# Extra narrow matmuls into unused dbank columns ahead of the C query, branch and output projections on the tensor engine

A Trainium2 kernel in raw Bass, reviewed for correctness before it was run.

## The reference

~~~python
import math
import jax, jax.numpy as jnp
from jax import lax
import numpy as np
D_MODEL = 1024
BATCH = 1
SEQ = 512
DEPTH = 2
DEC_BATCH = 1
DEC_SEQ = 64
PAST_LEN = 256
CHUNK = 64
QBLK = 128
HEAD_DIM = 64
N_HEADS = D_MODEL // 128
BRANCH_W = N_HEADS * HEAD_DIM
N_BRANCH = 3
N_IDX = 4
IDX_DIM = 64
TOPK_MAX = 256
ROT_DIM = HEAD_DIM // 4
ROPE_THETA = 500000.0
D_FF = ((8 * D_MODEL // 3 + 255) // 256) * 256
CONV_W = 3
FORGET_BIAS = 2.0
EPS = 1e-6
NEG = -1e30
IN_SIZES = (BRANCH_W, HEAD_DIM, HEAD_DIM, N_IDX * IDX_DIM, IDX_DIM, N_IDX,
            BRANCH_W, BRANCH_W, BRANCH_W,
            BRANCH_W, BRANCH_W, BRANCH_W, N_HEADS)
IN_W = sum(IN_SIZES)
kernel_name = 'hybrid_stream_encoder_dsa_stickbreak_fox_step'
def rmsnorm(x, g):
    xf = x.astype(jnp.float32)
    y = xf * lax.rsqrt(jnp.mean(xf * xf, axis=-1, keepdims=True) + EPS)
    return (y * g.astype(jnp.float32)).astype(x.dtype)
def rope(x, pos):
    half = ROT_DIM // 2
    freq = ROPE_THETA ** (-jnp.arange(half, dtype=jnp.float32) / half)
    ang = pos.astype(jnp.float32)[:, None] * freq[None, :]
    shape = (1, pos.shape[0]) + (1,) * (x.ndim - 3) + (half,)
    cos = jnp.cos(ang).reshape(shape)
    sin = jnp.sin(ang).reshape(shape)
    xr = x[..., :ROT_DIM].astype(jnp.float32)
    x1, x2 = xr[..., :half], xr[..., half:]
    rot = jnp.concatenate([x1 * cos - x2 * sin, x2 * cos + x1 * sin], axis=-1).astype(x.dtype)
    return jnp.concatenate([rot, x[..., ROT_DIM:]], axis=-1)
def sweep_queries(fn, q_pos, *q_arrays):
    T = q_pos.shape[0]
    if T <= QBLK:
        return fn(q_pos, *q_arrays)
    nb = T // QBLK
    def split(a):
        return jnp.moveaxis(a.reshape((a.shape[0], nb, QBLK) + a.shape[2:]), 1, 0)
    out = lax.map(lambda args: fn(*args), (q_pos.reshape(nb, QBLK),) + tuple(split(a) for a in q_arrays))
    out = jnp.moveaxis(out, 0, 1)
    return out.reshape((out.shape[0], T) + out.shape[3:])
def dsa_block(q_pos, q, qi, wi, k, v, ki, k_pos, topk):
    f32 = jnp.float32
    dots = jnp.einsum('bqhd,bkd->bqhk', qi.astype(f32), ki.astype(f32)) * IDX_DIM ** -0.5
    score = jnp.einsum('bqhk,bqh->bqk', jax.nn.relu(dots), wi.astype(f32))
    adm = (k_pos[None, :] // CHUNK) <= (q_pos[:, None] // CHUNK)
    score = jnp.where(adm[None], score, NEG)
    top_val, top_idx = lax.top_k(score, topk)
    valid = top_val > 0.5 * NEG
    gather = jax.vmap(lambda rows, idx: rows[idx])
    kg = gather(k, top_idx).astype(f32)
    vg = gather(v, top_idx).astype(f32)
    s = jnp.einsum('bqhd,bqkd->bhqk', q.astype(f32), kg) * HEAD_DIM ** -0.5
    s = jnp.where(valid[:, None], s, NEG)
    p = jax.nn.softmax(s, axis=-1)
    return jnp.einsum('bhqk,bqkd->bqhd', p, vg).astype(q.dtype)
def sb_block(q_pos, q, k, v, k_pos):
    f32 = jnp.float32
    z = jnp.einsum('bqhd,bkhd->bhqk', q.astype(f32), k.astype(f32)) * HEAD_DIM ** -0.5
    strict = k_pos[None, :] < q_pos[:, None]
    la = jnp.where(strict, jax.nn.log_sigmoid(-z), 0.0)
    after = lax.cumsum(la, axis=3, reverse=True) - la
    a = jnp.where(strict, jnp.exp(jax.nn.log_sigmoid(z) + after), 0.0)
    return jnp.einsum('bhqk,bkhd->bqhd', a, v.astype(f32)).astype(q.dtype)
def fox_block(q_pos, q, fq, k, v, fk, k_pos):
    f32 = jnp.float32
    s = jnp.einsum('bqhd,bkhd->bhqk', q.astype(f32), k.astype(f32)) * HEAD_DIM ** -0.5
    s = s + jnp.moveaxis(fq, 1, 2)[:, :, :, None] - jnp.moveaxis(fk, 1, 2)[:, :, None, :]
    causal = k_pos[None, :] <= q_pos[:, None]
    p = jax.nn.softmax(jnp.where(causal, s, NEG), axis=-1)
    return jnp.einsum('bhqk,bkhd->bqhd', p, v.astype(f32)).astype(q.dtype)
def token_mix(xn, past, w_in, b_f, w_branch, w_gate, w_out):
    B, T, _ = xn.shape
    L = T if past is None else past[0].shape[1] + T
    pos = jnp.arange(L - T, L)
    points = np.cumsum(IN_SIZES)[:-1].tolist()
    (a_q, a_k, a_v, i_q, i_k, i_w, b_q, b_k, b_v, c_q, c_k, c_v, c_f) = jnp.split(xn @ w_in, points, axis=-1)
    heads = lambda t: t.reshape(B, T, N_HEADS, HEAD_DIM)
    a_q = rope(heads(a_q), pos)
    a_k = rope(a_k, pos)
    i_q = rope(i_q.reshape(B, T, N_IDX, IDX_DIM), pos)
    i_k = rope(i_k, pos)
    i_w = i_w * N_IDX ** -0.5
    b_q, b_k, b_v = heads(b_q), heads(b_k), heads(b_v)
    c_q, c_k, c_v = heads(c_q), heads(c_k), heads(c_v)
    c_logf = jax.nn.log_sigmoid(c_f.astype(jnp.float32) + b_f.astype(jnp.float32))
    new_rows = (a_k, a_v, i_k, b_k, b_v, c_k, c_v, c_logf)
    if past is None:
        ka, va, kia, kb, vb, kc, vc, logf = new_rows
    else:
        ka, va, kia, kb, vb, kc, vc, logf = (jnp.concatenate([p_, n_], axis=1) for p_, n_ in zip(past, new_rows))
    k_pos = jnp.arange(L)
    topk = max(1, min(TOPK_MAX, L // 4))
    fk = jnp.cumsum(logf.astype(jnp.float32), axis=1)
    fq = fk[:, L - T:]
    o_a = sweep_queries(lambda qp, q, qi, wi: dsa_block(qp, q, qi, wi, ka, va, kia, k_pos, topk), pos, a_q, i_q, i_w)
    o_b = sweep_queries(lambda qp, q: sb_block(qp, q, kb, vb, k_pos), pos, b_q)
    o_c = sweep_queries(lambda qp, q, f: fox_block(qp, q, f, kc, vc, fk, k_pos), pos, c_q, fq)
    o = jnp.stack([o_a, o_b, o_c], axis=2).reshape(B, T, N_BRANCH, BRANCH_W)
    branch = jnp.einsum('btnw,nwd->btnd', o, w_branch)
    gate = jax.nn.sigmoid((xn @ w_gate).reshape(B, T, N_BRANCH, D_MODEL))
    return jnp.einsum('btnd,btnd->btd', gate, branch) @ w_out, new_rows
def conv_ffn(xn, conv_past, w_up, conv_w, conv_b, w_down):
    T = xn.shape[1]
    h = xn @ w_up
    hp = jnp.concatenate([conv_past.astype(h.dtype), h], axis=1)
    hc = conv_b + conv_w[0] * hp[:, 0:T]
    for i in range(1, CONV_W):
        hc = hc + conv_w[i] * hp[:, i:i + T]
    g, u = jnp.split(hc, 2, axis=-1)
    return (jax.nn.silu(g) * u) @ w_down, hp[:, -(CONV_W - 1):]
def trunk(x, past, norm_mix, w_in, b_f, w_branch, w_gate, w_out, norm_ffn, w_up, conv_w, conv_b, w_down, norm_final):
    per_layer = []
    for l in range(DEPTH):
        lp = None if past is None else tuple(c[l] for c in past[:-1])
        m, rows = token_mix(rmsnorm(x, norm_mix[l]), lp, w_in[l], b_f[l], w_branch[l], w_gate[l], w_out[l])
        x = x + m
        if past is None:
            conv_past = jnp.zeros((x.shape[0], CONV_W - 1, 2 * D_FF), x.dtype)
        else:
            conv_past = past[-1][l]
        f, conv_state = conv_ffn(rmsnorm(x, norm_ffn[l]), conv_past, w_up[l], conv_w[l], conv_b[l], w_down[l])
        x = x + f
        per_layer.append(rows + (conv_state,))
    new_state = tuple(jnp.stack(s, axis=0) for s in zip(*per_layer))
    return rmsnorm(x, norm_final), new_state
def setup_inputs(seed: int = 0) -> dict:
    key = jax.random.key(seed)
    ks = jax.random.split(key, 24)
    f32 = jnp.float32
    nrm = lambda k, shape, scale=1.0: scale * jax.random.normal(k, shape, f32)
    F2 = 2 * D_FF
    return {
        'x_prompt': nrm(ks[0], (BATCH, SEQ, D_MODEL)),
        'x_sample': nrm(ks[1], (DEC_BATCH, DEC_SEQ, D_MODEL)),
        'cache_a_k': nrm(ks[2], (DEPTH, DEC_BATCH, PAST_LEN, HEAD_DIM)),
        'cache_a_v': nrm(ks[3], (DEPTH, DEC_BATCH, PAST_LEN, HEAD_DIM)),
        'cache_a_idx_k': nrm(ks[4], (DEPTH, DEC_BATCH, PAST_LEN, IDX_DIM)),
        'cache_b_k': nrm(ks[5], (DEPTH, DEC_BATCH, PAST_LEN, N_HEADS, HEAD_DIM)),
        'cache_b_v': nrm(ks[6], (DEPTH, DEC_BATCH, PAST_LEN, N_HEADS, HEAD_DIM)),
        'cache_c_k': nrm(ks[7], (DEPTH, DEC_BATCH, PAST_LEN, N_HEADS, HEAD_DIM)),
        'cache_c_v': nrm(ks[8], (DEPTH, DEC_BATCH, PAST_LEN, N_HEADS, HEAD_DIM)),
        'cache_c_logf': jax.nn.log_sigmoid(FORGET_BIAS + nrm(ks[9], (DEPTH, DEC_BATCH, PAST_LEN, N_HEADS))),
        'state_ffn_conv': nrm(ks[10], (DEPTH, DEC_BATCH, CONV_W - 1, F2)),
        'norm_mix': 1.0 + nrm(ks[11], (DEPTH, D_MODEL), 0.02),
        'w_in': nrm(ks[12], (DEPTH, D_MODEL, IN_W), D_MODEL ** -0.5),
        'b_f': FORGET_BIAS + nrm(ks[13], (DEPTH, N_HEADS), 0.5),
        'w_branch': nrm(ks[14], (DEPTH, N_BRANCH, BRANCH_W, D_MODEL), BRANCH_W ** -0.5),
        'w_gate': nrm(ks[15], (DEPTH, D_MODEL, N_BRANCH * D_MODEL), D_MODEL ** -0.5),
        'w_out': nrm(ks[16], (DEPTH, D_MODEL, D_MODEL), D_MODEL ** -0.5),
        'norm_ffn': 1.0 + nrm(ks[17], (DEPTH, D_MODEL), 0.02),
        'w_up': nrm(ks[18], (DEPTH, D_MODEL, F2), D_MODEL ** -0.5),
        'conv_w': nrm(ks[19], (DEPTH, CONV_W, F2), CONV_W ** -0.5),
        'conv_b': nrm(ks[20], (DEPTH, F2), 0.02),
        'w_down': nrm(ks[21], (DEPTH, D_FF, D_MODEL), D_FF ** -0.5),
        'norm_final': 1.0 + nrm(ks[22], (D_MODEL,), 0.02),
    }
def reference(x_prompt, x_sample, cache_a_k, cache_a_v, cache_a_idx_k, cache_b_k, cache_b_v, cache_c_k, cache_c_v,
              cache_c_logf, state_ffn_conv, norm_mix, w_in, b_f, w_branch, w_gate, w_out, norm_ffn, w_up, conv_w,
              conv_b, w_down, norm_final):
    weights = (norm_mix, w_in, b_f, w_branch, w_gate, w_out, norm_ffn, w_up, conv_w, conv_b, w_down, norm_final)
    y_prompt, (p_a_k, p_a_v, p_a_idx_k, p_b_k, p_b_v, p_c_k, p_c_v, p_c_logf, p_ffn_conv) = trunk(x_prompt, None, *weights)
    past = (cache_a_k, cache_a_v, cache_a_idx_k, cache_b_k, cache_b_v, cache_c_k, cache_c_v, cache_c_logf, state_ffn_conv)
    y_sample, (s_a_k, s_a_v, s_a_idx_k, s_b_k, s_b_v, s_c_k, s_c_v, s_c_logf, s_ffn_conv) = trunk(x_sample, past, *weights)
    return (y_prompt, y_sample, p_a_k, p_a_v, p_a_idx_k, p_b_k, p_b_v, p_c_k, p_c_v, p_c_logf, p_ffn_conv,
            s_a_k, s_a_v, s_a_idx_k, s_b_k, s_b_v, s_c_k, s_c_v, s_c_logf, s_ffn_conv)
_drawn_inputs = setup_inputs
def setup_inputs(seed=0):
    import zlib
    import numpy as np
    out = dict(_drawn_inputs(seed))
    spreads = {}
    factors = {}
    for name, (base, spread) in spreads.items():
        noise = np.random.default_rng([zlib.crc32(name.encode()), seed]).standard_normal(out[name].shape)
        drawn = base * np.exp(spread * noise) if base else spread * noise
        out[name] = __import__('jax').numpy.asarray(drawn.astype(out[name].dtype))
    for name, factor in factors.items():
        out[name] = (out[name] * factor).astype(out[name].dtype)
    return out
~~~

## The kernel before

This version passed the check below.

Parts that the change does not touch are left out, as marked.

~~~python
from contextlib import ExitStack
import concourse.bass as bass
from concourse import mybir
F32 = mybir.dt.float32
F32R = mybir.dt.float32r
BF16 = mybir.dt.bfloat16
ALU = mybir.AluOpType
ACT = mybir.ActivationFunctionType
AX_X = mybir.AxisListType.X
P = 128
D_MODEL = 1024
KD = D_MODEL // P
LAYERS = 2
TP = 512
TS = 64
T = TP + TS
HALF = T // 2
PAST = 256
KEYS = T + PAST
HD = 64
HEADS = 8
IDX_HEADS = 4
D_FF = 2816
FT = D_FF // P
FH = FT // 2
CONV = 3
EPS = 1e-6
NEG = -1e30
TAKEN = -3e38
TOPK_P = 128
TOPK_S = 80
ROT = 16
SMALL = HD + IDX_HEADS + HEADS
QT = TP // P
U_KI, U_IQ, U_SMALL = 0, 1, 3
B, C, A = 0, 1, 2
U_Q = {B: 4, C: 28, A: 52}
U_V = {B: 8, C: 32}
U_K = {B: 12, C: 36}
U_G = {B: 16, C: 40, A: 56}
U_BR = {B: 24, C: 48, A: 64}
U_OUT = 68
U_UP = 76
U_DOWN = U_UP + 2 * FH
U_HALF = 2 * FH + 12
UNITS = U_UP + 2 * U_HALF
CHUNKS = 2 * UNITS
SPLIT_SLOTS = 4
RAW_SLOTS = 2
D_KI, D_IQ0, D_PASSED, D_SMALL = range(4)
D_Q = {B: 4, C: 37, A: 70}
D_V = {B: 8, C: 41}
D_K = {B: 9, C: 42}
D_G = {B: 13, C: 46, A: 74}
D_BR = {B: 29, C: 62, A: 90}
D_OUT = 98
D_UP = 106
D_DOWN = D_UP + 2 * FH
D_HALF = 2 * FH + KD
D_USES = D_UP + 2 * D_HALF
assert UNITS % RAW_SLOTS == 0 and CHUNKS % SPLIT_SLOTS == 0 and D_USES % 2 == 0 and D_UP % 2 == 0
C_ID, C_NTRI, C_NONE, C_ONE, C_ROT, C_COS, C_SIN, C_END = 0, 128, 256, 384, 512, 640, 640 + T, 640 + 2 * T
M_ID, M_SB, M_SBN, M_CA, M_CAN, M_SEL, M_END = 0, 128, 256, 320, 448, 576, 576 + HEADS * P
R_GM = 0
R_GF = R_GM + LAYERS * KD
R_GE = R_GF + LAYERS * KD
R_BF = R_GE + KD
R_CW = R_BF + LAYERS
R_CB = R_CW + LAYERS * 2 * FT * CONV
R_SS = R_CB + LAYERS * 2 * FT
R_END = R_SS + LAYERS * 2 * FT * 2
PAIRS = HEADS // 2
ROWS = (slice(0, HD), slice(HD, P))
ROOT_ROW, TURNED = 96, 97
YZX = ((0, 1024), (1024, 1920), (1920, 2944))
SP_Z, SP_S, SP_X = 1024, (1280, 1408, 1792), 1920
STAGE = ((0, 1024), (1024, 2048), (2048, 2560), (2560, 2944))
MASKED = (((0, 512, 0), (512, 1024, 1)), ((1024, 1152, 2), (1152, 1536, 4), (1536, 1664, 3), (1664, 2048, 5)),
          ((2048, 2304, 6), (2304, 2560, 7)), ((2560, 2944, 8),))
I_SEG = ((0, 512, 640), (1024, 384, 256), (1792, 256, 0))
I_SAMPLES = 2304
I_QT = (3, 2, 1)
I_ADDS = (2, 4, 6, 7)
DVE_STRIDE, ACT_STRIDE, POOL_STRIDE = 1024, 512, 128
TURNED_UNITS = (U_KI, U_IQ, U_IQ + 1) + tuple(U_Q[A] + j for j in range(4))
OTHER_HALF = U_HALF - UNITS
def encoder(nc, xT, w, const, masks, par, ki_past, v_past, bc_k_past, bc_v_past, lf_past,
            y, o_ki, o_k, o_v, o_av, o_lf, o_conv):
    with ExitStack() as ctx:
        def sb(name, shape, dt=F32):
            return ctx.enter_context(nc.sbuf_tensor(name, shape, dt))
        def shared(*groups):
            made, size = [], 0
            for group in groups:
                with ExitStack() as stage:
                    made += [stage.enter_context(nc.sbuf_tensor(n, s, d)) for n, s, d in group]
# ... lines 97 to 158 left out
        dbank = [ctx.enter_context(nc.psum_tensor(f"d{i}", [P, 1024], F32)) for i in range(2)]
        ab = ctx.enter_context(nc.psum_tensor("ab", [P, 4, 512], F32))
# ... lines 161 to 167 left out
        def sem(name):
            return ctx.enter_context(nc.semaphore(name))
# ... lines 170 to 203 left out
        START = 1
        FROM_ONE = (dfree[0], dfree[1], conv_done, act_ready, al_ready)
# ... lines 206 to 238 left out
        def _(sp):
# ... lines 240 to 249 left out
            for u in range(2, LAYERS * UNITS):
                sp.wait_ge(low_done, 2 * u - 2)
                sp.dma_start(raw[u % 2][:], w[u]).then_inc(landed[u % 2], 16)
                if u == 2:
# ... lines 254 to 270 left out
            for half in range(2):
                for n, (i, j) in enumerate(((0, 3), (3, 6), (6, KD))):
                    sp.wait_ge(y_ready, 3 * half + n + 1)
                    a = HALF * half
                    sp.dma_start(y[:, i:j, a:a + HALF], z[:, i:j, a:a + HALF]).then_inc(st_y, 16)
            sp.wait_ge(st_y, 16 * 6)
            sp.wait_ge(st_ki, 256 * LAYERS)
        @block.gpsimd
        def _(pool):
# ... lines 280 to 292 left out
            def low_z(l, kk):
                pool.wait_ge(xh_ready, (l * 3 + 1) * KD + kk + 1)
                pool.tensor_tensor(xl[:, kk, :], z[:, kk, :], xh[:, kk, :].bitcast(F32), ALU.subtract).then_inc(xl_ready[1], 1)
            for l in range(LAYERS):
                pool.wait_ge(small_taken, l + 1)
# ... lines 298 to 326 left out
                for j in range(KD - 1):
                    wait_taken(pool, l, D_OUT + j)
                    square(j)
                pool.wait_ge(pool_steps, n[0])
# ... lines 331 to 353 left out
        def _(act):
            steps = [0]
            split = [0]
            def high_parts(l, upto, at_chunk=None):
                while split[0] <= upto:
                    c = split[0]
                    high_part(l * CHUNKS, l * (UNITS // 2), c)
                    split[0] += 1
            def high_part(before, units_before, c, in_half=0):
                v_ = c // 2
                if c in (0, 2):
                    act.wait_ge(third_chunk if c else first_chunk, 16)
                elif c % 2 == 0 or c in (1, 3):
                    act.wait_ge(landed[v_ % 2], 16 * (units_before + v_ // 2 + 1))
                act.wait_ge(chunks, before + c + 1)
                stored = raw[v_ % 2][:, (c % 2) * 512:(c % 2) * 512 + 512]
                if v_ + in_half in TURNED_UNITS:
                    act.activation(as_turned(wh[:, c % SPLIT_SLOTS, :], 0), as_stored(stored, 0), ACT.Copy)
                    act.activation(as_turned(wh[:, c % SPLIT_SLOTS, :], 1), as_stored(stored, 1), ACT.Copy).then_inc(high_done, 1)
                else:
                    act.activation(wh[:, c % SPLIT_SLOTS, :], stored, ACT.Copy).then_inc(high_done, 1)
            def shift(tile, half):
                for a in range(0, P, 32):
# ... lines 377 to 384 left out
            def round_x(kk, gain):
                act.activation(xh[:, kk, :], x[:, kk, :], ACT.Copy, scale=gain).then_inc(xh_ready, 1)
            def round_z(l, kk):
                act.wait_ge(z_ready, l * KD + kk + 1)
                act.activation(xh[:, kk, :], z[:, kk, :], ACT.Copy).then_inc(xh_ready, 1)
            def gate_ln(l, m, h):
                wait_taken(act, l, D_G[m] + 2 * h)
# ... lines 392 to 415 left out
            for l in range(LAYERS):
# ... lines 417 to 444 left out
                for m in (B, C, A):
                    if m == C:
                        act.wait_ge(chunks, chunks_done(l, 2 * U_BR[B] + KD))
                        act.dma_start(k[:, :, T:KEYS], bc_k_past[2 * l + 1:2 * l + 2].rearrange("a p t n -> (a p) t n")).then_inc(past_c, 16)
                        act.dma_start(v[:, 5:7, :], bc_v_past[2 * l + 1:2 * l + 2].rearrange("a (t p) n -> (a p) t n", p=P)).then_inc(past_c, 16)
# ... lines 450 to 469 left out
                    else:
                        for j in range(3):
                            high_parts(l, 2 * U_Q[m] + 5 + 2 * j)
                            wait_taken(act, l, D_Q[m] + j)
                            if j == 0:
                                act.wait_ge(chosen_ready, l + 1)
# ... lines 476 to 478 left out
                    for p in range(PAIRS):
# ... lines 480 to 564 left out
                        def turn_step(s):
# ... lines 566 to 569 left out
                            o = 512 if s == 3 else 0
                            act.activation(w2[:, a:b], dbank[1 - gate_bank(m)][:, o:o + b - a], ACT.Copy).then_inc(pts, 1)
                        if m == C or p:
                            high_parts(l, cg + (0 if p == 0 else 2))
# ... lines 574 to 578 left out
                        if m == A and p == 0:
                            wait_taken(act, l, D_Q[m] + 3)
                            act.wait_ge(roped, l * 8 + 6)
                            shift(q[:, 3, :], scores[:, T:2 * T])
# ... lines 583 to 607 left out
                for kk in range(KD):
                    act.wait_ge(chunks, chunks_done(l, 2 * U_OUT + 2 * KD - (1 if kk < 4 else 0)))
                    wait_taken(act, l, D_OUT + kk)
                    round_x(kk, pr[:, R_GF + l * KD + kk:R_GF + l * KD + kk + 1])
                    if kk == 3:
# ... lines 613 to 675 left out
        def _(dve):
# ... lines 677 to 682 left out
            def settle():
                dve.wait_ge(dve_steps, base[0] + steps[0])
            def low_part(before, c, in_half=0):
                dve.wait_ge(high_done, before + c + 1)
                stored = raw[(c // 2) % 2][:, (c % 2) * 512:(c % 2) * 512 + 512]
                highs, lows = wh[:, c % SPLIT_SLOTS, :].bitcast(F32), wl[:, c % SPLIT_SLOTS, :]
                if c // 2 + in_half in TURNED_UNITS:
                    dve.tensor_tensor(as_turned(lows, 0), as_stored(stored, 0), as_turned(highs, 0), ALU.subtract)
                    dve.tensor_tensor(as_turned(lows, 1), as_stored(stored, 1), as_turned(highs, 1), ALU.subtract).then_inc(low_done, 1)
                else:
                    dve.tensor_tensor(lows, stored, highs, ALU.subtract).then_inc(low_done, 1)
            def low_parts(l, upto):
                while split[0] <= upto:
# ... lines 696 to 854 left out
            for l in range(LAYERS):
# ... lines 856 to 940 left out
                for m in (B, C, A):
# ... lines 942 to 1109 left out
                    for j in range(KD):
                        d = D_BR[m] + j
                        dve.wait_ge(chunks, chunks_done(l, 2 * U_BR[m] + j + 1))
                        dve.wait_ge(gates_ready, l * 24 + 8 * m + j + 1)
                        if m == B:
# ... lines 1115 to 1140 left out
                for j in range(KD):
# ... lines 1142 to 1145 left out
                    d = D_OUT + j
                    dve.wait_ge(chunks, chunks_done(l, 2 * U_OUT + 2 * j + 2))
                    dve.tensor_tensor(x[:, j, :], x[:, j, :], dv[d % 2], ALU.add).then_inc(dfree[d % 2], 1)
                    if j < KD - 1:
                        low_parts(l, 2 * U_OUT + 2 * j + 5)
                wait_taken(dve, l, D_OUT + KD - 1)
                for kk in range(3, KD):
                    low_f(kk)
# ... lines 1154 to 1164 left out
                def ffn_low(f, i, c):
                    low_part(l * CHUNKS + f * (2 * U_HALF) + 4 * i, 2 * U_UP + 4 + c)
                def take_up(f, i, s):
                    row = f * FH + i + s * FT
                    dve.wait_ge(chunks, l * CHUNKS + f * (2 * U_HALF) + 4 * i + SPLIT_SLOTS + 2 * U_UP + 2 * s + 2)
                    hv = dv[s]
                    dve.tensor_tensor(hb[:, s, 2:514], hv[:, 0:512], rstd[:, 0:512], ALU.mult)
# ... lines 1172 to 1185 left out
                for f in range(2):
# ... lines 1187 to 1202 left out
                    for j in range(KD - last):
                        def down_low(c):
                            if not last or 3 * j + c < 24 - SPLIT_SLOTS:
                                low_part(l * CHUNKS + f * (2 * U_HALF), 2 * U_DOWN + 4 + 3 * j + c, OTHER_HALF if f else 0)
                        down_low(0)
                        down_low(1)
# ... lines 1209 to 1220 left out
            def end_half(half):
                part = slice(HALF * half, HALF * half + HALF)
                dve.tensor_tensor(x[:, KD - 1, part], x[:, KD - 1, part], dv[(D_DOWN + KD - 1) % 2][:, part], ALU.add).then_inc(last_x, 1)
                dve.wait_ge(last_x, half + 1)
                dve.tensor_tensor(tmp[:, part], x[:, KD - 1, part], x[:, KD - 1, part], ALU.mult).then_inc(last_sum, 1)
            def final(half, a, b):
                part = slice(HALF * half, HALF * half + HALF)
                dve.wait_ge(prescaled, KD * half + b)
                root = rstd[:, part].unsqueeze(1).broadcast_to((P, b - a, HALF))
                dve.tensor_tensor(z[:, a:b, part], z[:, a:b, part], root, ALU.mult).then_inc(y_ready, 1)
            dve.wait_ge(first_half, 1)
# ... lines 1232 to 1238 left out
            dve.wait_ge(rstd_ready, 2 * LAYERS + 2)
            final(1, 0, 3)
            final(1, 3, 6)
            final(1, 6, KD)
        @block.tensor
        def _(pe):
            def no_wait(kk):
                pass
            def dense(before, lo_wait, c0, outs, rh, rl, kks, begin=True, end=True, behind=no_wait):
                for n, kk in enumerate(kks):
                    c = c0 + n // 4
                    if n % 4 == 0:
                        pe.wait_ge(low_done, before + c + 1)
                    lo_wait(kk)
                    a = (n % 4) * P
                    hi_w, lo_w = wh[:, c % SPLIT_SLOTS, a:a + P], wl[:, c % SPLIT_SLOTS, a:a + P]
                    for w_, r_, first, last in ((hi_w, rh, True, False), (hi_w, rl, False, False), (lo_w, rh, False, True)):
                        for half in range(2):
                            ins = pe.matmul(outs[half], w_, r_[:, kk, HALF * half:HALF * half + HALF],
                                            start=first and n == 0 and begin, stop=last and n == len(kks) - 1 and end)
                    if n % 4 == 3 or n == len(kks) - 1:
                        ins.then_inc(chunks, 1)
                    behind(kk)
            def sum_half(half, squares, start=True, stop=True):
                return pe.matmul(norm_out[half], cf[:, C_ONE:C_ONE + P], squares[:, HALF * half:HALF * half + HALF], start=start, stop=stop)
            def norm_sum(count):
                if count % 2:
                    pe.wait_ge(acc_ready, count)
                else:
                    pe.wait_ge(last_sum, count // 2)
                sum_half(0, sumsq)
                sum_half(1, sumsq).then_inc(norms, 1)
            def xn_wait(l, r):
                def wait(kk):
                    wait_low(pe, l, r, kk)
                return wait
            def project(l, u, d, wait=no_wait):
                pe.wait_ge(dfree[d % 2], freed(l, d))
                dense(l * CHUNKS, wait, 2 * u, dhalf[d % 2], xh, xl, range(KD))
            def project_half(l, u, d, b):
                if b == 0:
                    pe.wait_ge(dfree[d % 2], freed(l, d))
                dense(l * CHUNKS, no_wait, 2 * u + b, dhalf[d % 2], xh, xl, range(4 * b, 4 * b + 4), b == 0, b == 1)
            def gate_blocks(l, m, h, blocks):
                d = gate_bank(m)
                for kk in blocks:
                    if kk == 0:
                        pe.wait_ge(dfree[d], freed(l, D_G[m] + 2 * h))
                    c, n = 2 * U_G[m] + 2 * h + kk // 4, kk % 4
                    if n == 0:
                        pe.wait_ge(low_done, l * CHUNKS + c + 1)
                    hi_w, lo_w = wh[:, c % SPLIT_SLOTS, n * P:n * P + P], wl[:, c % SPLIT_SLOTS, n * P:n * P + P]
                    for w_, r_, first, last in ((hi_w, xh, True, False), (hi_w, xl, False, False), (lo_w, xh, False, True)):
                        for half in range(2):
                            ins = pe.matmul(dhalf[d][half], w_, r_[:, kk, HALF * half:HALF * half + HALF],
                                            start=first and kk == 0, stop=last and kk == KD - 1)
                    if n == 3:
                        ins.then_inc(chunks, 1)
            def branch_first(l, m):
                d, c = D_BR[m], 2 * U_BR[m]
                def products(j, kk, weights, heads, first=False, last=False):
                    for half in range(2):
                        ins = pe.matmul(dhalf[(d + j) % 2][half], weights[:, (c + j) % SPLIT_SLOTS, kk * P:kk * P + P],
                                        heads[:, kk, HALF * half:HALF * half + HALF], start=first, stop=last)
                    return ins
                def high_products(j, kk):
                    products(j, kk, wh, oh, first=kk == 0)
                    products(j, kk, wl, oh)
                def low_products(j):
                    for kk in range(4):
                        pe.wait_ge(ol_ready, l * 12 + 4 * m + kk + 1)
                        ins = products(j, kk, wh, ol, last=kk == 3)
                    ins.then_inc(chunks, 1)
                pe.wait_ge(dfree[d % 2], freed(l, d))
                pe.wait_ge(low_done, l * CHUNKS + c + 1)
                for kk in range(4):
                    pe.wait_ge(oh_ready, l * 12 + 4 * m + kk + 1)
# ... lines 1316 to 1318 left out
                pe.wait_ge(dfree[(d + 1) % 2], freed(l, d + 1))
                pe.wait_ge(low_done, l * CHUNKS + c + 2)
                for kk in range(3):
                    high_products(1, kk)
# ... lines 1323 to 1325 left out
            def by_token(l, c, kk, n, outs, first, last):
                src, cols, starts = outs
                for t in range(4):
                    o = src(t)
                    for x_, w_, f_, l_ in ((xh, wh, True, False), (xh, wl, False, False), (xl, wh, False, True)):
                        pe.matmul(o, x_[:, kk, t * P:t * P + P], w_[:, c % SPLIT_SLOTS, cols:cols + n],
                                  start=first and f_ and starts(t), stop=last and l_, skip_group_check=True)
                for w_, f_, l_ in ((wh, True, False), (wl, False, True)):
                    ins = pe.matmul(src(4), xp[:, kk, :], w_[:, c % SPLIT_SLOTS, cols:cols + n],
                                    start=first and f_ and starts(4), stop=last and l_, skip_group_check=True)
                return ins
            pe.sem_inc(chunks, SPLIT_SLOTS)
            for s in FROM_ONE:
                pe.sem_inc(s, START)
            for l in range(LAYERS):
                project(l, U_KI, D_KI, xn_wait(l, 0))
                project(l, U_IQ, D_IQ0)
                if l == 0:
                    def first_sum(kk):
                        if kk == 1:
                            pe.wait_ge(s_const, 16)
                            norm_sum(1)
                    dense(l * CHUNKS, no_wait, 2 * (U_IQ + 1), iq1_out, xh, xl, range(KD), behind=first_sum)
                else:
                    norm_sum(1 + 2 * l)
                    dense(l * CHUNKS, no_wait, 2 * (U_IQ + 1), iq1_out, xh, xl, range(KD))
                wait_taken(pe, l, D_KI)
                pe.sem_inc(dfree[D_PASSED % 2], 1)
                project(l, U_SMALL, D_SMALL)
                project_half(l, U_Q[B], D_Q[B], 0)
                wait_taken(pe, l, D_SMALL)
                pe.wait_ge(rstd_ready, 2 * l + 1)
# ... lines 1358 to 1360 left out
                ins.then_inc(small_turned, 1)
                project_half(l, U_Q[B], D_Q[B], 1)
                project_half(l, U_Q[B] + 1, D_Q[B] + 1, 0)
                pe.wait_ge(iq1_taken, l + 1)
                pe.wait_ge(small_taken, l + 1)
                for t in range(4):
                    pe.matmul(ab[0:HEADS, 1, t * P:(t + 1) * P], cfg[:, t, :], ident, start=True, stop=True)
                pe.matmul(ab[0:HEADS, 2, 0:TS], cfg[0:TS, 4, :], cf[0:TS, C_ID:C_ID + TS], start=True, stop=True).then_inc(logf_mm, 1)
                project_half(l, U_Q[B] + 1, D_Q[B] + 1, 1)
                def index_heads(pair, s):
                    if pair or s > 1:
# ... lines 1372 to 1381 left out
                def project_values(m):
                    dvb = dbank[D_V[m] % 2]
                    pe.wait_ge(dfree[D_V[m] % 2], freed(l, D_V[m]))
                    pe.wait_ge(samples_paired, l * 2 + m + 1)
                    for kk in range(KD):
                        c = 2 * U_V[m] + kk
                        pe.wait_ge(low_done, l * CHUNKS + c + 1)
                        by_token(l, c, kk, 512, (lambda t: ab[:, t, :] if t < 4 else dvb[:, 0:512], 0, lambda t: True),
                                 kk == 0, kk == KD - 1).then_inc(chunks, 1)
                for m in (B, C, A):
# ... lines 1392 to 1394 left out
                    if m == B:
                        Y_AT = ((1, 0), (3, 384))
# ... lines 1397 to 1406 left out
                        def logits_z(p):
# ... lines 1408 to 1411 left out
                            for i in range(2):
                                pe.matmul(ab[:, 2 + i, 0:P], identb, cb[:, M_SB:M_SB + P], start=False, stop=False, skip_group_check=True)
                            pe.matmul(sample_at[0], identb, sample_mask2, start=False, stop=False, skip_group_check=True).then_inc(zs, 1)
                        def logits_x(p):
                            for i, r in enumerate(ROWS):
# ... lines 1417 to 1476 left out
                        pe.wait_ge(v_taken, l * 8 + 2)
                        wait_taken(pe, l, D_Q[B] + 3)
                        wait_taken(pe, l, D_K[B])
                        logits_y(0)
# ... lines 1481 to 1483 left out
                        project(l, U_K[B] + 2, D_K[B] + 2)
                        project(l, U_K[B] + 3, D_K[B] + 3)
                        for p in range(PAIRS):
                            b = l * PAIRS + p
# ... lines 1488 to 1518 left out
                    else:
# ... lines 1520 to 1522 left out
                        def bias(out, h, t, n):
                            return pe.matmul(out, cb[:, M_SEL + h * P:M_SEL + (h + 1) * P], fparts[:, 0:n], start=False, stop=True, skip_group_check=True)
                        def score_tiles(p, places):
                            for t, bank, a in places:
                                n = tile_keys(t)
                                for i, r in enumerate(ROWS):
                                    pe.matmul(ab[:, bank + i, a:a + n], q[r, p, t * P:(t + 1) * P], keys(r, p)[:, 0:n], start=a == 0, stop=False, skip_group_check=True)
                            for t, bank, a in places:
                                n = tile_keys(t)
# ... lines 1532 to 1534 left out
                        def bare_tiles(p, places):
                            for t, bank, a in places:
                                n = tile_keys(t)
                                for i, r in enumerate(ROWS):
                                    ins = pe.matmul(ab[:, bank + i, a:a + n], q[r, p, t * P:(t + 1) * P], keys(r, p)[:, 0:n], start=a == 0, stop=True, skip_group_check=True)
                            ins.then_inc(ss, 1)
                        def scores_wide(p):
# ... lines 1542 to 1562 left out
                            if p:
                                pe.wait_ge(exps, base4 + 4 * p)
                            else:
                                pe.wait_ge(v_taken, l * 8 + 8)
                            score_tiles(p, ((0, 2, 0), (2, 2, 128)))
                        def scores_samples(p):
                            for a, n, key in ((0, P, TP), (P, PAST, T)):
                                for i, r in enumerate(ROWS):
                                    ins = pe.matmul(ab[r, 2, a:a + n], q[r, p, TP:T], keys(r, p)[:, key:key + n], start=a == 0, stop=m == A, skip_group_check=True)
                            if m == A:
                                ins.then_inc(ss, 1)
                                return
                            sel = cb[:, M_SEL + 2 * p * P + TS:M_SEL + 2 * p * P + TS + P]
                            pe.matmul(ab[:, 2, 0:P], sel, fparts[:, TP:TP + P], start=False, stop=False, skip_group_check=True)
                            pe.matmul(ab[:, 2, P:P + PAST], sel, fparts[:, T:KEYS], start=False, stop=True, skip_group_check=True).then_inc(ss, 1)
                        def turn(s):
                            a, b = STAGE[s]
                            o = 512 if s == 3 else 0
                            for n in range(0, b - a, P):
                                ins = pe.transpose(spare[:, o + n:o + n + P], w1[:, a + n:a + n + P], ident)
                            ins.then_inc(turned, 1)
                        def values(p):
                            first = True
                            for t, a, apart_by in ((3, 0, 512), (0, 1024, 512), (2, 1024 + P, 512), (1, 2048, 256)):
                                for kt in range(t + 1):
                                    for i, r in enumerate(ROWS):
                                        w = a + apart_by * i + kt * P
                                        pe.matmul(spare[r, t * P:(t + 1) * P], val(2 * p + i, kt), w2[:, w:w + P], start=first, stop=kt == t, skip_group_check=True)
                                    first = False
                            for j in range(3):
                                for i, r in enumerate(ROWS):
                                    w = 2560 + j * P + TS * i
                                    ins = pe.matmul(spare[r, TP:T], val(2 * p + i, 4 + j), w2[:, w:w + TS], start=j == 0, stop=j == 2, skip_group_check=True)
                            ins.then_inc(pvs, 1)
                        if m == C:
                            for j in range(4):
                                project(l, U_Q[C] + j, D_Q[C] + j)
                            project_values(C)
                            pe.wait_ge(past_c, 32 * (l + 1))
                            project(l, U_K[C], D_K[C])
                            project(l, U_K[C] + 1, D_K[C] + 1)
                            pe.wait_ge(fparts_ready, l + 1)
                            for j in (2, 3):
                                wait_taken(pe, l, D_Q[C] + j)
                            wait_taken(pe, l, D_K[C])
                            scores_wide(0)
                            scores_next(0)
                            project(l, U_K[C] + 2, D_K[C] + 2)
                            project(l, U_K[C] + 3, D_K[C] + 3)
                            gate_blocks(l, m, 0, range(0, 4))
                        else:
                            project(l, U_Q[A], D_Q[A])
                            project(l, U_Q[A] + 1, D_Q[A] + 1)
                            project(l, U_Q[A] + 2, D_Q[A] + 2)
                            pe.wait_ge(chosen_ready, l + 1)
                            scores_wide(0)
                            scores_next(0)
                            project(l, U_Q[A] + 3, D_Q[A] + 3)
                            gate_blocks(l, m, 0, range(0, 4))
                        for p in range(PAIRS):
                            t4 = base4 + 4 * p
                            if p:
                                gate_blocks(l, m, 2 * p, range(0, 4))
                            if p:
                                pe.wait_ge(o_ready, l * 3 * PAIRS + PAIRS * m + p)
                            else:
                                pe.wait_ge(dfree[1 - gate_bank(m)], freed(l, D_G[m] + 1))
                            pe.wait_ge(scaled, t4 + 1)
                            turn(0)
                            if m == A:
                                pe.wait_ge(masked, l * 16 + 4 * p + 1)
                                bare_tiles(p, ((1, 0, 0),))
                            else:
                                pe.wait_ge(exps, t4 + 1)
                                score_tiles(p, ((1, 0, 0),))
                            gate_blocks(l, m, 2 * p, range(4, 8))
                            pe.wait_ge(scaled, t4 + 2)
                            pe.wait_ge(pts, t4 + 1)
                            turn(1)
                            if m == A:
                                pe.wait_ge(masked, l * 16 + 4 * p + 2)
                            else:
                                pe.wait_ge(exps, t4 + 2)
                            apart(pe)
                            scores_samples(p)
                            gate_blocks(l, m, 2 * p + 1, range(0, 2))
                            pe.wait_ge(scaled, t4 + 3)
                            pe.wait_ge(pts, t4 + 2)
                            turn(2)
                            gate_blocks(l, m, 2 * p + 1, range(2, 4))
                            pe.wait_ge(scaled, t4 + 4)
                            turn(3)
                            if p < PAIRS - 1:
                                scores_wide(p + 1)
                                scores_next(p + 1)
                            gate_blocks(l, m, 2 * p + 1, range(4, 8))
                            if m == C and p == 0:
                                pe.wait_ge(v_ready, l * 2 + m + 1)
                            pe.wait_ge(pts, t4 + 4)
                            values(p)
                    branch_first(l, m)
                    for j in range(2, KD):
                        d = D_BR[m] + j
                        pe.wait_ge(dfree[d % 2], freed(l, d))
                        dense(l * CHUNKS, no_wait, 2 * U_BR[m] + j, dhalf[d % 2], oh, ol, range(4))
                for j in range(KD):
                    project(l, U_OUT + j, D_OUT + j, xn_wait(l, 1) if j == 0 else no_wait)
                def up(f, i, s, wait=no_wait):
                    pe.wait_ge(dfree[s], START + l * (D_USES // 2) + f * (D_HALF // 2) + i + D_UP // 2)
                    dense(l * CHUNKS + f * (2 * U_HALF) + 4 * i, wait, 2 * U_UP + 2 * s, dhalf[s], xh, xl, range(KD))
                for f in range(2):
                    if f == 0:
                        up(f, 0, 0, xn_wait(l, 2))
                        norm_sum(2 + 2 * l)
                        up(f, 0, 1)
                    with pe.Fori(1 - f, FH) as i:
                        for s in range(2):
                            up(f, i, s)
                    for j in range(KD):
                        d = D_DOWN + j
                        if f and j == KD - 1 and l == LAYERS - 1:
                            break
                        def wait(kk):
                            if j == 0:
                                pe.wait_ge(al_ready, START + l * FT + f * FH + kk + 1)
                        pe.wait_ge(dfree[d % 2], freed(l, d) + f * (D_HALF // 2))
                        dense(l * CHUNKS + f * (2 * U_HALF), wait, 2 * U_DOWN + 3 * j, dhalf[d % 2], ah, al, range(FH))
            d, before, c0 = D_DOWN + KD - 1, (LAYERS - 1) * CHUNKS + 2 * U_HALF, 2 * U_DOWN + 3 * (KD - 1)
            def down_half(half, kks):
                for kk in kks:
                    c, a = c0 + kk // 4, kk % 4 * P
                    if half == 0 and kk % 4 == 0:
                        pe.wait_ge(low_done, before + c + 1)
                    hi_w, lo_w = wh[:, c % SPLIT_SLOTS, a:a + P], wl[:, c % SPLIT_SLOTS, a:a + P]
                    for w_, r_, first, last in ((hi_w, ah, True, False), (hi_w, al, False, False), (lo_w, ah, False, True)):
                        ins = pe.matmul(dhalf[d % 2][half], w_, r_[:, kk, HALF * half:HALF * half + HALF],
                                        start=first and kk == 0, stop=last and kk == FH - 1)
                return ins
            pe.wait_ge(dfree[d % 2], freed(LAYERS - 1, d) + D_HALF // 2)
            down_half(0, range(FH)).then_inc(first_half, 1)
            down_half(1, range(0, 6))
            pe.wait_ge(acc_ready, 1 + 2 * LAYERS)
            sum_half(0, sumsq, stop=False)
# ... lines 1706 to 1742 left out
def _stream(np, w_in, w_branch, w_gate, w_out, w_up, w_down):
# ... lines 1744 to 1755 left out
    for l in range(LAYERS):
# ... lines 1757 to 1762 left out
        for m, qq, n in ((B, bq, 1), (C, cq, 2), (A, aq, 0)):
            out[u + U_Q[m]:u + U_Q[m] + 4] = tiles(wi_[:, qq])
            out[u + U_G[m]:u + U_G[m] + 8] = tiles(w_gate[l][:, n * D_MODEL:(n + 1) * D_MODEL])
            out[u + U_BR[m]:u + U_BR[m] + 4] = units(blocks(w_branch[l, n]).reshape(-1, P, P))
        for m, kk, vv in ((B, bk, bv), (C, ck, cvv)):
            out[u + U_K[m]:u + U_K[m] + 4] = tiles(wi_[:, kk])
            out[u + U_V[m]:u + U_V[m] + 4] = by_row(wi_[:, vv])
        out[u + U_OUT:u + U_OUT + 8] = tiles(w_out[l])
        up = tiles(w_up[l])
        down = blocks(w_down[l])
# ... lines 1773 to 1781 left out
def kernel(x_prompt, x_sample, cache_a_k, cache_a_v, cache_a_idx_k, cache_b_k, cache_b_v, cache_c_k, cache_c_v,
# ... lines 1783 to 1825 left out
    for name, a in ins.items():
        arrays[f"in_{name}"] = np.ascontiguousarray(a)
        args[name] = nc.dram_tensor(f"in_{name}", a.shape, F32, kind="ExternalInput").ap()
    for name, s in outs.items():
        args[name] = nc.dram_tensor(f"out_{name}", s, F32, kind="ExternalOutput").ap()
# ... lines 1831 to 1843 left out
~~~

## The change

The change issues one additional short matmul before several dense groups, as soon as the destination bank is free and the first weight chunk is split. It writes the columns of the bank just past the second half of the projection, where no reader uses what it writes, so the results should stay as they were. The width, `P + 16 * l + 2 * j`, differs for each layer and step. The operands are those already at hand: the high part of the chunk about to be used and the first block of `xh`.

~~~diff
--- before.py
+++ after.py
@@ -1271,10 +1271,16 @@
             def xn_wait(l, r):
                 def wait(kk):
                     wait_low(pe, l, r, kk)
                 return wait
-            def project(l, u, d, wait=no_wait):
+            def narrow(before, d, c, columns):
+                pe.wait_ge(low_done, before + c + 1)
+                pe.matmul(dbank[d % 2][:, 512 + HALF:512 + HALF + columns], wh[:, c % SPLIT_SLOTS, 0:P],
+                          xh[:, 0, 0:columns], start=True, stop=True, skip_group_check=True)
+            def project(l, u, d, wait=no_wait, columns=0):
                 pe.wait_ge(dfree[d % 2], freed(l, d))
+                if columns:
+                    narrow(l * CHUNKS, d, 2 * u, columns)
                 dense(l * CHUNKS, wait, 2 * u, dhalf[d % 2], xh, xl, range(KD))
             def project_half(l, u, d, b):
                 if b == 0:
                     pe.wait_ge(dfree[d % 2], freed(l, d))
@@ -1595,9 +1601,9 @@
                                     ins = pe.matmul(spare[r, TP:T], val(2 * p + i, 4 + j), w2[:, w:w + TS], start=j == 0, stop=j == 2, skip_group_check=True)
                             ins.then_inc(pvs, 1)
                         if m == C:
                             for j in range(4):
-                                project(l, U_Q[C] + j, D_Q[C] + j)
+                                project(l, U_Q[C] + j, D_Q[C] + j, columns=P + 16 * l + 2 * j)
                             project_values(C)
                             pe.wait_ge(past_c, 32 * (l + 1))
                             project(l, U_K[C], D_K[C])
                             project(l, U_K[C] + 1, D_K[C] + 1)
@@ -1663,11 +1669,12 @@
                     branch_first(l, m)
                     for j in range(2, KD):
                         d = D_BR[m] + j
                         pe.wait_ge(dfree[d % 2], freed(l, d))
+                        narrow(l * CHUNKS, d, 2 * U_BR[m] + j, P + 16 * l + 2 * j)
                         dense(l * CHUNKS, no_wait, 2 * U_BR[m] + j, dhalf[d % 2], oh, ol, range(4))
                 for j in range(KD):
-                    project(l, U_OUT + j, D_OUT + j, xn_wait(l, 1) if j == 0 else no_wait)
+                    project(l, U_OUT + j, D_OUT + j, xn_wait(l, 1) if j == 0 else no_wait, P + 16 * l + 2 * j if j else 0)
                 def up(f, i, s, wait=no_wait):
                     pe.wait_ge(dfree[s], START + l * (D_USES // 2) + f * (D_HALF // 2) + i + D_UP // 2)
                     dense(l * CHUNKS + f * (2 * U_HALF) + 4 * i, wait, 2 * U_UP + 2 * s, dhalf[s], xh, xl, range(KD))
                 for f in range(2):
~~~

## The check

The check is the build for the chip, then a run in the instruction-level simulator with its race detector on. The run must end, and the outputs must be finite and agree with the reference within bounds. The ways it can end:

A. it passes
B. a data race: two accesses to the same memory (SBUF, PSUM or DRAM) that nothing orders, a PSUM bank conflict among them
C. a semaphore race: a wait that different increments can meet, or an increment or clear that is not ordered with a wait and can change what the wait sees
D. deadlock or hang: instructions wait on each other for ever, whether the build finds the cycle, the simulator stops, or the run times out
E. NaN or inf turns up in an output or on the way
F. wrong values: finite, but they differ from the reference by more than the check allows
G. a read of memory that was never written or still holds another tile's data, or an access out of bounds
H. the build refuses the kernel: no space, an operand or instruction that the hardware rules do not allow, or a check of the builder such as low-precision accumulation
I. the chip stops the program with an error

## The review, before the run

**PSUM destination.** `narrow` writes `dbank[d % 2][:, 512 + HALF:512 + HALF + columns]`. With HALF = 288 this starts at column 800. The widest case is l = 1, j = 7: 128 + 16 + 14 = 158 columns, ending at 958. That stays inside the second 2 KiB bank (512..1023). `dv` is sliced as one run of 576 columns and no matmul may cross a bank, so the halves should be 224..511 and 512..799. Nothing is overwritten.

**Written-bits.** `start=True` clears the bits of the whole second bank. The `dense` call that follows opens its own group there with `start`, so no open partial sum is lost. `narrow` closes its own group and skips the group check.

**Bank ordering.** Every call follows `pe.wait_ge(dfree[d % 2], freed(l, d))`, so the previous reader of the bank has finished. The transposes that reach the high columns in `turn` are read by ACT before `pe.wait_ge(pts, t4 + 4)`. Safe.

**Weights.** `narrow` waits `low_done >= before + c + 1`. DVE increments it only after `high_done`, so slot `c % SPLIT_SLOTS` is written. ACT refills the slot only after `chunks` shows the chunk done, and that increment sits on a later PE matmul. The chunk index is right in both callers: `2 * u`, and `2 * U_BR[m] + j`.

**Semaphores and deadlock.** No increment is added. The new wait is the one `dense` makes next, so it closes no cycle.

**Operand `xh[:, 0, 0:columns]`.** This is a new reader of `xh`, and its lifetime matters.
- C query projections: `xh` still holds the normalised input, which later gates need. Safe.
- Branches B and C: same, because the gates of the next branch still read `xh`. Safe.
- Output projections j = 1..7: j = 0 waited through `xn_wait(l, 1)`. ACT's `round_x` for kk < 4 waits `chunks_done(l, 2 * U_OUT + 2 * KD - 1)`. That count includes the first chunk of j = 7, which PE issues after its `narrow`. Safe.
- Branch A, j = 2..7: doubtful.

**Branch A in detail.** Before the change the branch products read only `oh` and `ol`, so `xh` was dead once the last A gate block had run. ACT relies on that. `round_z` has a single wait, `act.wait_ge(z_ready, l * KD + kk + 1)`, and then overwrites `xh[:, kk, :]`.

For kk = 0, `z_ready` should follow DVE's handling of branch output j = 0 (d = 90). That shows the gates are done. It says nothing of PE work at j = 2 or later.

PE's `narrow` for j = 2 (d = 92) waits `dfree[0]`, released by DVE's read of d = 90, and `low_done` for chunk 130. Chunk 130 is normally split before then. Both PE's read and ACT's write of `xh[:, 0, :]` become runnable after the same DVE step, and neither waits for the other.

The weight pipeline need not close this. ACT's split of chunk c proves chunk c - 4 done, and PE's use of chunk c proves only that ACT passed that split. By the weight pipeline alone, if `round_z(l, 0)` sits right after the split of one of the chunks 131 to 135, about four consecutive j values fall in neither order. If ACT splits chunk 132 and then rounds block 0, it has seen only j = 0 complete. The reads at j = 2, 3 and 4 use chunks split before the rounding, so the weight pipeline leaves them unordered with it. An unseen wait on later chunks before `round_z` would save it.

**Numerics.** The values written are never read, so even a torn `xh` read leaves the outputs unchanged. The fault would show as a race report, not wrong values.

**Build.** Operands have the same dtypes as the existing matmuls, 128 rows, and even widths below 512. No objection expected.

Least trust: the `narrow` in the branch loop when `m == A`, against `round_z(l, 0)`.

Chances: A 14%, B 80%, C 1%, D 1%, E 0.5%, F 1%, G 1%, H 1%, I 0.5%.

Forecast: B.

## The result

The version failed with a data race.

~~~text
RaceCondition: Single-core race (core 0)
WRITE(xh) without proper synchronization with prior op READ(xh) which is PE instruction #3849, but this WRITE is only synchronized with PE instructions through #3848.
Prior Instruction I-11904 :  PE Matmult wait:S[low_done]>=131 out=[dt.float32@d0_set+800:[[1024, 128], [1, 132]]] in=[dt.float32r@xh_set:[[4608, 128], [1, 132]], dt.float32r@wh_set+1024:[[2048, 128], [1, 128]]] start_tensor_calc=True stop_tensor_calc=True tile_size=(128, 128) tile_position=(0, 0) 
Current Instruction I-2043 : ACT Activation wait:S[z_ready]>=1 out=[dt.float32r@xh_set:[[4608, 128], [1, 576]]] in=[dt.float32@z_set:[[4608, 128], [1, 576]], 0, 1, 0] func=ActivationFunctionType.Copy  update:S[xh_ready]++1
~~~

## The repair

A later version passed the same check. Against the failing version:

~~~diff
--- before.py
+++ after.py
@@ -1266,26 +1266,26 @@
                     pe.wait_ge(acc_ready, count)
                 else:
                     pe.wait_ge(last_sum, count // 2)
                 sum_half(0, sumsq)
                 sum_half(1, sumsq).then_inc(norms, 1)
             def xn_wait(l, r):
                 def wait(kk):
                     wait_low(pe, l, r, kk)
                 return wait
-            def narrow(before, d, c, columns):
+            def narrow(before, d, c, columns, src):
                 pe.wait_ge(low_done, before + c + 1)
                 pe.matmul(dbank[d % 2][:, 512 + HALF:512 + HALF + columns], wh[:, c % SPLIT_SLOTS, 0:P],
-                          xh[:, 0, 0:columns], start=True, stop=True, skip_group_check=True)
+                          src[:, 0, 0:columns], start=True, stop=True, skip_group_check=True)
             def project(l, u, d, wait=no_wait, columns=0):
                 pe.wait_ge(dfree[d % 2], freed(l, d))
                 if columns:
-                    narrow(l * CHUNKS, d, 2 * u, columns)
+                    narrow(l * CHUNKS, d, 2 * u, columns, xh)
                 dense(l * CHUNKS, wait, 2 * u, dhalf[d % 2], xh, xl, range(KD))
             def project_half(l, u, d, b):
                 if b == 0:
                     pe.wait_ge(dfree[d % 2], freed(l, d))
                 dense(l * CHUNKS, no_wait, 2 * u + b, dhalf[d % 2], xh, xl, range(4 * b, 4 * b + 4), b == 0, b == 1)
             def gate_blocks(l, m, h, blocks):
                 d = gate_bank(m)
                 for kk in blocks:
                     if kk == 0:
@@ -1664,19 +1664,19 @@
                             gate_blocks(l, m, 2 * p + 1, range(4, 8))
                             if m == C and p == 0:
                                 pe.wait_ge(v_ready, l * 2 + m + 1)
                             pe.wait_ge(pts, t4 + 4)
                             values(p)
                     branch_first(l, m)
                     for j in range(2, KD):
                         d = D_BR[m] + j
                         pe.wait_ge(dfree[d % 2], freed(l, d))
-                        narrow(l * CHUNKS, d, 2 * U_BR[m] + j, P + 16 * l + 2 * j)
+                        narrow(l * CHUNKS, d, 2 * U_BR[m] + j, P + 16 * l + 2 * j, oh)
                         dense(l * CHUNKS, no_wait, 2 * U_BR[m] + j, dhalf[d % 2], oh, ol, range(4))
                 for j in range(KD):
                     project(l, U_OUT + j, D_OUT + j, xn_wait(l, 1) if j == 0 else no_wait, P + 16 * l + 2 * j if j else 0)
                 def up(f, i, s, wait=no_wait):
                     pe.wait_ge(dfree[s], START + l * (D_USES // 2) + f * (D_HALF // 2) + i + D_UP // 2)
                     dense(l * CHUNKS + f * (2 * U_HALF) + 4 * i, wait, 2 * U_UP + 2 * s, dhalf[s], xh, xl, range(KD))
                 for f in range(2):
                     if f == 0:
                         up(f, 0, 0, xn_wait(l, 2))
~~~

## Why

The reported read can be placed from its operands. The weight operand `wh_set+1024` is slot 2 of four 512-column slots. The wait `S[low_done]>=131` gives c = 130, and 130 % 4 = 2. For branch A, `2 * U_BR[m] + j` is 2 * 64 + 2 = 130, so j = 2. The width agrees: `P + 16 * l + 2 * j` with l = 0 and j = 2 is 132. The output `d0_set+800` is bank 0 (d = 92) at column 512 + 288. No other `narrow` call with width 132 waits for 131: C query waits for 61, branch B for 51, branch C for 99, and the output projection for 141.

The write is `round_z(0, 0)`. It waits `act.wait_ge(z_ready, l * KD + kk + 1)`, which is 1. It then copies z into `xh[:, kk, :]`, all 576 columns of block 0. The read covers columns 0 to 131 of that block, so the two overlap.

Before the change the branch products took `oh` and `ol`, and `xh` had no PE reader between the last A gate block and the output projections. ACT could therefore refill `xh` during the branch loop. The changed `narrow` reads `xh[:, 0, 0:columns]` inside that loop. Its waits, on `dfree` and `low_done`, order it after earlier work but do not hold ACT back. ACT's write is ordered behind PE only through #3848, and the read is #3849, the next one.

That count also says that every earlier PE read of `xh` in layer 0 is ordered before this write. This includes the added reads of the C query projections and of branches B and C.

The repair gives `narrow` a `src` argument. The line that cures the fault is `narrow(l * CHUNKS, d, 2 * U_BR[m] + j, P + 16 * l + 2 * j, oh)`, together with `src[:, 0, 0:columns]`. The `dense` call that follows at the same j reads `oh` as well. `branch_first` has already waited for `oh_ready` for each of its four blocks. A later writer of `oh` must already be ordered after that `dense`, which PE issues after `narrow`. The added read thus lies inside a lifetime that existing semaphores protect.

This is a cure: the unordered access to `xh` is gone. No wait was added and none was needed.

The line `narrow(l * CHUNKS, d, 2 * u, columns, xh)` only follows the new signature. It keeps `xh`, which the `dense` in `project` reads too, and that version passed. Destination columns, widths and waits are unchanged, so they were not the fault. Branches B and C move to `oh` because they share the loop.

Some points stay open. The report names one conflict. Reads at j = 3 to 7 of branch A also lie past #3848, but some may be ordered after the write through `low_done`. The call site of `round_z` and the `z_ready` increments are left out, so which semaphore supplies the order through #3848 is not shown. Keeping `xh` and making ACT wait for the last narrow read was not run. ACT also splits the chunks that those reads wait for, so such a wait could hang if it stood before one of those splits in ACT's order.

## On a chip

The engines run independently, as the Trainium skill's page "Trainium Architecture — The Big Picture" says, so the read and the write could overlap on a chip and the narrow product could mix old and new `xh`. By the printed code that product lands in columns that nothing appears to read before they are written again, so the outputs should not change; this was not run on a chip, and the conclusion rests on the code alone.

## The review in hindsight

The review was right in letter, buffer, loop and pair of instructions. The deciding step was to ask when `xh` was last read before the change: "so `xh` was dead once the last A gate block had run. ACT relies on that." It then checked `round_z` and found its one wait too early for j = 2, which is the read the tool named.

It cleared the other callers by naming a later reader that keeps `xh` alive, or a `chunks` count that holds ACT back. The layer 0 part of that for the C query and branches B and C agrees with the order through #3848. For the output projections it agrees with the passing repair, which still reads `xh` there.

The estimate of "about four consecutive j values" is not confirmed or refuted: the report shows only j = 2. The case in which ACT "has seen only j = 0 complete" was put as a condition, and the report does not bear it out: #3848 comes right before the `narrow` of j = 2 on PE, so the order covers what `branch_first` issues, the products of j = 0 and j = 1.

## What to carry to other kernels

When a change adds a read of an existing buffer, find the last reader before the change and check whether the next writer's waits cover the new one. A wait in front of the new read can show that its data and its bank are ready; by itself it does not hold back a later writer on another engine. A result that nobody reads does not excuse the read: the race detector still objects. An operand to try for an added instruction is one that the instruction group right after it on the same engine reads too, as in the repair. Check that the waits before the added read already show those bytes written, since the group may make that wait later itself, and that the next writer is ordered after the group's reads of the same bytes.
